# A change to a kernel

A Trainium2 kernel in Tile for eight cores. Each change is traced through the code before it is run; then its result is given, and at the end why.

## The inputs

From the reference program:

~~~python
D_MODEL = 2048
BATCH = 1
SEQ = 256
DEPTH = 1
GRID_W = 64
MIX_WIDTH = D_MODEL
NA_WIDTH = D_MODEL // 4
NA_HEAD_DIM = 64
NA_HEADS = NA_WIDTH // NA_HEAD_DIM
NA_WIN_ROWS = 8
NA_WIN_COLS = 16
RW_WIDTH = 3 * D_MODEL // 8
RW_HEAD_DIM = 64
RW_HEADS = RW_WIDTH // RW_HEAD_DIM
DECAY_LORA = 64
ICLR_LORA = 64
GATE_LORA = 128
RET_WIDTH = MIX_WIDTH - NA_WIDTH - RW_WIDTH
RET_HEAD_DIM = 128
RET_HEADS = RET_WIDTH // RET_HEAD_DIM
RET_CHUNK = 128
NA_IN_COLS = 3 * NA_WIDTH
RW_IN_COLS = 3 * RW_WIDTH + 2 * DECAY_LORA + 2 * ICLR_LORA + GATE_LORA
RET_IN_COLS = 4 * RET_WIDTH
IN_COLS = NA_IN_COLS + RW_IN_COLS + RET_IN_COLS
D_FF = 4 * D_MODEL
NORM_EPS = 1e-6
LNX_EPS = 64e-5
kernel_name = 'hybrid_natten_rwkv7_retention_encoder'
_drawn_inputs = setup_float32
def setup_float32(seed: int = 0) -> dict:
    key = jax.random.key(0)
    ks = jax.random.split(key, 24)
    f32 = jnp.float32
    def nrm(k, shape, scale):
        return jax.random.normal(k, shape, f32) * scale
    def gain(k, shape, base=1.0):
        return base + 0.05 * jax.random.normal(k, shape, f32)
    return {
        'x': nrm(ks[0], (BATCH, SEQ, D_MODEL), 1.0),
        'pre_mix_g': gain(ks[1], (DEPTH, D_MODEL)),
        'w_in': nrm(ks[2], (DEPTH, D_MODEL, IN_COLS), D_MODEL ** -0.5),
        'na_rpb': nrm(ks[3], (DEPTH, NA_HEADS, 2 * NA_WIN_ROWS - 1, 2 * NA_WIN_COLS - 1), 0.5),
        'rw_mu_prev': jax.random.uniform(ks[4], (DEPTH, RW_IN_COLS), f32, 0.0, 0.5),
        'rw_mu_next': jax.random.uniform(ks[5], (DEPTH, RW_IN_COLS), f32, 0.0, 0.5),
        'rw_w0': jax.random.uniform(ks[6], (DEPTH, 2, RW_WIDTH), f32, -4.0, 1.0),
        'rw_w2': nrm(ks[7], (DEPTH, 2, DECAY_LORA, RW_WIDTH), 0.5 * DECAY_LORA ** -0.5),
        'rw_a0': nrm(ks[8], (DEPTH, 2, RW_WIDTH), 0.5),
        'rw_a2': nrm(ks[9], (DEPTH, 2, ICLR_LORA, RW_WIDTH), 0.5 * ICLR_LORA ** -0.5),
        'rw_k_k': gain(ks[10], (DEPTH, RW_WIDTH), 0.85),
        'rw_k_a': gain(ks[11], (DEPTH, RW_WIDTH), 1.0),
        'rw_r_k': nrm(ks[12], (DEPTH, RW_HEADS, RW_HEAD_DIM), 0.1),
        'rw_g2': nrm(ks[13], (DEPTH, GATE_LORA, RW_WIDTH), GATE_LORA ** -0.5),
        'rw_lnx_g': gain(ks[14], (DEPTH, RW_WIDTH)),
        'rw_lnx_b': nrm(ks[15], (DEPTH, RW_WIDTH), 0.02),
        'w_out': nrm(ks[16], (DEPTH, MIX_WIDTH, D_MODEL), MIX_WIDTH ** -0.5),
        'post_mix_g': gain(ks[17], (DEPTH, D_MODEL)),
        'pre_mlp_g': gain(ks[18], (DEPTH, D_MODEL)),
        'w_up': nrm(ks[19], (DEPTH, D_MODEL, D_FF), D_MODEL ** -0.5),
        'w_down': nrm(ks[20], (DEPTH, D_FF, D_MODEL), D_FF ** -0.5),
        'post_mlp_g': gain(ks[21], (DEPTH, D_MODEL)),
    }
def setup_float32(seed=0):
    import zlib
    import numpy as np
    out = dict(_drawn_inputs(seed))
    spreads = {}
    factors = {'rw_w2': 2.84, 'rw_k_k': 4.04, 'rw_lnx_b': 5.356}
    for name, (base, spread) in spreads.items():
        noise = np.random.default_rng([zlib.crc32(name.encode()), seed]).standard_normal(out[name].shape)
        drawn = base * np.exp(spread * noise) if base else spread * noise
        out[name] = __import__('jax').numpy.asarray(drawn.astype(out[name].dtype))
    for name, factor in factors.items():
        out[name] = (out[name] * factor).astype(out[name].dtype)
    return out
def setup_inputs():
    return {k: jnp.asarray(v).astype(jnp.bfloat16) for k, v in setup_float32(0).items()}
~~~

## The kernel

This version passes the check below. Parts that the changes do not touch are left out, as marked.

~~~python
import numpy as np
import ml_dtypes
from concourse import mybir
import concourse.bass as bass
AF = mybir.ActivationFunctionType
ALU = mybir.AluOpType
BF = mybir.dt.bfloat16
F32 = mybir.dt.float32
AX = mybir.AxisListType
RG = [list(range(8))]
EPS = 1e-6
LNX_EPS = 64e-5
# ... lines 13 to 19 left out
def _constants():
    p = np.arange(128)
    ident = np.eye(128, dtype=np.float32)
    s, t = p[:, None], p[None, :]
    tri = [
        (s <= t).astype(np.float32) - (s <= 63),
        (s < t).astype(np.float32) - (s <= 63),
        (s >= t).astype(np.float32) - (s >= 64),
        (s > t).astype(np.float32) - (s >= 64),
    ]
# ... lines 30 to 37 stand in the diff
        swap[2 * i, 2 * i + 1] = 1
    mst = [(s < t).astype(np.float32), (s > t).astype(np.float32)]
    c = np.arange(64)
    st = np.clip(c - 8, 0, 48)
    ok = (c[None, :] >= st[:, None]) & (c[None, :] < st[:, None] + 16)
# ... lines 43 to 49 stand in the diff
    cf = np.concatenate([ident, ones, np.cos(ang), np.sin(ang)], axis=1).astype(np.float32)
    m = np.arange(256)
    dist = np.abs(m[:, None] - m[None, :])
    dm = []
    for h in range(6):
# ... lines 55 to 74 stand in the diff
    ) as dp:
        mx_cm = tc.sbuf_pool(name="mx", bufs=1)
        mx = mx_cm.__enter__()
        def bank(name):
            return pp.tile([128, 512], F32, tag="bank", name=name)
        def bankb(name):
            return pp.tile([128, 1024], BF, tag="bank", name=name)
        negh = sb.tile([128, 256], F32, name="negh")
        G.memset(negh[:], -0.5)
        def rsq(o, i, n):
            G.tensor_tensor(out=o, in0=i, in1=negh[:, 0:n], op=ALU.pow)
        x_sb = mx.tile([128, 2, 2048], BF, name="x_sb")
# ... lines 87 to 99 stand in the diff
            return sb.tile(shape, BF, name=name, tag="w4k", bufs=16)
# ... lines 101 to 153 stand in the diff
        wout = ins["w_out"][0]
        SY.dma_start(out=wo_t[:], in_=wout[bass.ds(p6 * 128 + 1280, 128), :])
        SY.dma_start(out=wo_n[:], in_=wout[bass.ds(pid * 64, 64), :])
        SY.dma_start(out=wo_w[:], in_=wout[bass.ds(p6 * 128 + 512, 128), :])
        wup = [wtile(f"wup{q}", [128, 2, 1024]) for q in range(8)]
        wupr = ins["w_up"][0].rearrange("(k p) f -> p k f", p=128)
        for q in range(8):
# ... lines 161 to 179 stand in the diff
        sinT = cf[:, 512:768]
        gT = sb.tile([128, 64], F32, name="gT")
        g0T = mx.tile([128, 16], F32, name="g0T")
        pg = bankb("pg")
        T.transpose(pg[:, 0:16], rows_g[0:16, :], ident[0:16, 0:16])
        V.tensor_copy(g0T[:], pg[:, 0:16])
        pT = mx.tile([128, 21], F32, name="pT")
# ... lines 187 to 189 left out
        hT = mx.tile([128, 16, 256], BF, name="hT")
        ms = mx.tile([128, 2], F32, name="ms")
        junk = mx.tile([128, 2048], BF, name="junk", tag="jk")
        rst = mx.tile([128, 2], F32, name="rst")
        for t in range(2):
# ... lines 195 to 200 stand in the diff
                k = 4 * q + j
                for t in range(2):
                    T.transpose(
                        px[:, 256 * j + 128 * t : 256 * j + 128 * t + 128], x_sb[:, t, 128 * k : 128 * k + 128], ident
# ... lines 205 to 210 left out
        rsb = mx.tile([128, 256], F32, name="rsb")
# ... lines 212 to 216 left out
        V.tensor_copy(rsb[:], pr[:, 0:256])
        c0 = mx.tile([128, 6], F32, name="c0")
        G.tensor_tensor(out=c0[:], in0=pT[:, 0:6], in1=pT[:, 6:12], op=ALU.add)
# ... lines 220 to 228 stand in the diff
            ps = bank("pz")
            for k in range(16):
                T.matmul(ps[0:m, 0:256], lhsT=w[:, k, lo : lo + m], rhs=hT[:, k, :], start=(k == 0), stop=(k == 15))
            return ps
        def shifted(j, w, lo):
            ps = zproj(w, lo, 128)
            V.tensor_tensor(out=zp[:, j, 1:257], in0=ps[:, 0:256], in1=rsb[:], op=ALU.mult)
            po = bank("pshift")
# ... lines 237 to 253 stand in the diff
                T.matmul(
                    pw[:, o : o + 128], lhsT=thw[:, 128 * c : 128 * c + 128], rhs=w2z[:, d, :], start=False,
                    stop=True, skip_group_check=True,
                )
        thw2 = mx.tile([128, 512], F32, name="thw2")
        S.activation(out=thw2[:], in_=pw[:], func=AF.Tanh, scale=0.5)
# ... lines 260 to 281 left out
        G.tensor_tensor(out=ssc[:], in0=wend[:, :, 0], in1=wend[:, :, 1], op=ALU.mult)
        po = shifted(4, wl, 128)
# ... lines 284 to 289 left out
        G.tensor_scalar(out=a0h[:], in0=pT[:, 14:16], scalar1=0.5, scalar2=None, op0=ALU.mult)
# ... lines 291 to 294 left out
        V.tensor_scalar(out=ahn[:], in0=tha[:], scalar1=-0.5, scalar2=-0.5, op0=ALU.mult, op1=ALU.add)
        kah = mx.tile([128, 2], F32, name="kah")
        G.tensor_scalar(out=kah[:, 0:1], in0=pT[:, 17:18], scalar1=0.5, scalar2=None, op0=ALU.mult)
        G.tensor_scalar(out=kah[:, 1:2], in0=pT[:, 17:18], scalar1=-0.5, scalar2=1.0, op0=ALU.mult, op1=ALU.add)
        kdm = mx.tile([128, 2, 256], BF, name="kdm")
        V.tensor_scalar(out=kdm[:], in0=tha[:], scalar1=kah[:, 0:1], scalar2=kah[:, 1:2], op0=ALU.mult, op1=ALU.add)
        po = shifted(1, wr[1], 0)
        kS = mx.tile([128, 256], BF, name="kS")
        sqk = mx.tile([128, 256], BF, name="sqk")
        S.copy(kS[:], po[:, 0:256])
        S.activation(out=sqk[:], in_=po[:, 0:256], func=AF.Square, scale=pT[:, 16:17])
# ... lines 306 to 317 stand in the diff
            return a.rearrange("p d c t -> p d (c t)")
        AR = mx.tile([128, 2, 2, 2, 128], BF, name="AR")
        B = mx.tile([128, 2, 2, 128], BF, name="B")
        K = mx.tile([128, 2, 2, 128], BF, name="K")
        kd = mx.tile([128, 2, 256], BF, name="kd")
# ... lines 323 to 327 left out
        V.tensor_tensor(out=nb[:], in0=bc2(kkn[:]), in1=ahn[:], op=ALU.mult)
        V.tensor_tensor(out=f2(B[:]), in0=nb[:], in1=f2(WV[:]), op=ALU.mult)
        V.tensor_tensor(out=kd[:], in0=bc2(kS[:]), in1=kdm[:], op=ALU.mult)
        V.tensor_tensor(out=f2(K[:]), in0=kd[:], in1=f2(WV[:]), op=ALU.mult)
        po = shifted(0, wr[0], 0)
        rS = mx.tile([128, 256], BF, name="rS")
# ... lines 334 to 336 left out
        po = shifted(2, wr[2], 0)
        vS = mx.tile([128, 256], BF, name="vS")
# ... lines 339 to 354 left out
        for h in range(2):
# ... lines 356 to 374 left out
            for d in range(2):
                V.tensor_tensor(
                    out=L[h][:, d], in0=pl[:, 256 * d : 256 * d + 256].rearrange("p (c t) -> p c t", c=2),
                    in1=mst[1 - d].unsqueeze(1).broadcast_to([128, 2, 128]), op=ALU.mult,
                )
        for h in range(2):
# ... lines 381 to 386 stand in the diff
                        rhs=AR[hs, d, c].rearrange("p e t -> p (e t)"), start=True, stop=True,
                    )
                pkv = pk[:].rearrange("p (c e t) -> p c e t", c=2, e=2)
                S.copy(MAK[h][:, d], pkv[:, :, 0, :])
# ... lines 391 to 393 left out
        TT = [None, None]
        pT_acc = [None, None]
        for h in range(2):
            t0 = mx.tile([128, 2, 2, 128], BF, name=f"TT{h}", bufs=2, tag=f"TT{h}")
            V.tensor_tensor(
                out=t0[:].rearrange("p d c t -> p (d c) t"), in0=LT[h][:].rearrange("p d c t -> p (d c) t"),
                in1=ident.unsqueeze(1).broadcast_to([128, 4, 128]), op=ALU.add,
            )
            TT[h] = t0
            pT_acc[h] = bank(f"pTa{h}")
# ... lines 404 to 409 stand in the diff
                    d, c = q // 2, q % 2
# ... lines 411 to 427 left out
                t1 = mx.tile([128, 2, 2, 128], BF, name=f"TT{h}", bufs=2, tag=f"TT{h}")
# ... lines 429 to 435 left out
        for d in range(2):
            c1 = d
            T.transpose(pn[:, 256 * d : 256 * d + 128], B[:, d, c1, :], ident)
            T.transpose(pn[:, 256 * d + 128 : 256 * d + 256], K[:, d, c1, :], ident)
        BKn = mx.tile([128, 2, 2, 128], BF, name="BKn")
        S.copy(BKn[:].rearrange("p d e f -> p (d e f)"), pn[:, 0:512])
# ... lines 442 to 455 stand in the diff
        T.matmul(pS[:, 0:128], lhsT=zer, rhs=ident, start=True, stop=True, skip_group_check=True)
        for i, (h, d) in enumerate(HD):
# ... lines 458 to 463 stand in the diff
                out=S0[:, d, :], in0=pS[:, 64 * d : 64 * d + 64], scalar1=ssc[:, d : d + 1], scalar2=None, op0=ALU.mult
            )
        X2 = mx.tile([128, 4, 64], BF, name="X2")
        for h in range(2):
            hs = slice(64 * h, 64 * h + 64)
            px2 = bank("px2")
            T.matmul(px2[:, 0:128], lhsT=zer, rhs=ident, start=True, stop=True, skip_group_check=True)
            for d in range(2):
                c2 = 1 - d
                T.matmul(px2[:, 64 * d : 64 * d + 64], lhsT=MAK[h][:, d, c2, :], rhs=vch(c2, h), start=False, stop=False, skip_group_check=True)
# ... lines 474 to 483 stand in the diff
        for h in range(2):
            hs = slice(64 * h, 64 * h + 64)
            py = bank("py")
            T.matmul(py[hs, 0:256], lhsT=zer[:, 0:64], rhs=hT[:, 0, :], start=True, stop=True, skip_group_check=True)
# ... lines 488 to 494 left out
            for d in range(2):
                i = 2 * h + d
                c2 = 1 - d
# ... lines 498 to 521 stand in the diff
        S.activation(out=sqy[:], in_=pyc[:, 0:256], func=AF.Square)
# ... lines 523 to 630 stand in the diff
        xoT = sb.tile([128, 16, 32], F32, name="xoT")
# ... lines 632 to 637 left out
        for j2 in range(8):
            po = bank("po")
# ... lines 640 to 651 left out
            src = po[:].rearrange("p (e s t) -> p e s t", e=2, s=8)
            dst = snd1[:, :, 2 * j2 : 2 * j2 + 2, :].rearrange("p s e t -> p e s t")
            (V.tensor_copy if j2 % 2 == 0 else S.copy)(dst, src)
        def a2a(dst, src):
            with tc.collective(replica_groups=RG, shared_outs=[dst], sems=1) as cc:
                (recv,) = cc.sems
                inc = cc.remote_dma_broadcast_einops(dst, src, remote_sem=recv, rearrange="R P S F -> S P R F")
                cc.wait_inc(recv, inc, acquire=[dst])
        def ag(dst, src):
            with tc.collective(replica_groups=RG, shared_outs=[dst], sems=1) as cc:
                (recv,) = cc.sems
                inc = cc.remote_dma_broadcast_einops(dst, src, remote_sem=recv, repeat="R p f -> S p R f")
                cc.wait_inc(recv, inc, acquire=[dst])
# ... lines 665 to 670 stand in the diff
            return gT[:, 16 * i : 16 * i + 16].unsqueeze(2).broadcast_to([128, 16, 32])
# ... lines 672 to 679 left out
        for s in range(8):
            T.matmul(pY[:], lhsT=ident, rhs=rcv1[:, s].rearrange("p j t -> p (j t)"), start=(s == 0), stop=(s == 7))
        sq1 = ff.tile([128, 16, 32], BF, name="sq1")
        S.activation(out=sq1[:].rearrange("p j t -> p (j t)"), in_=pY[:], func=AF.Square)
        yg = ff.tile([128, 16, 32], F32, name="yg")
# ... lines 685 to 692 stand in the diff
        h2 = ff.tile([128, 16, 32], BF, name="h2")
        V.tensor_tensor(out=h2[:], in0=x1[:], in1=bg(2), op=ALU.mult)
# ... lines 695 to 697 left out
        S.activation(out=sq2[:], in_=x1[:], func=AF.Square)
        pm2 = sumsq(sq2, "pm2")
        s2 = ff.tile([128, 32], F32, name="s2")
        V.tensor_scalar(out=s2[:], in0=pm2[:, 0:32], scalar1=1.0 / 2048, scalar2=EPS, op0=ALU.mult, op1=ALU.add)
# ... lines 702 to 725 left out
        V.tensor_tensor(out=us[:], in0=v3(pU[:]), in1=bt(s2[:]), op=ALU.mult)
        sq3 = ff.tile([128, 16, 32], BF, name="sq3")
        S.activation(out=sq3[:], in_=us[:], func=AF.Square)
# ... lines 729 to 736 stand in the diff
        V.tensor_tensor(out=xf[:].rearrange("p g c t -> p c g t"), in0=cg(us[:]), in1=cg(x1[:]), op=ALU.add)
        pf = bankb("pf")
        for g in range(4):
            T.transpose(pf[:, 128 * g : 128 * g + 128], xf[:, g].rearrange("p c t -> p (c t)"), ident)
# ... lines 741 to 748 left out
~~~

## The check

Each version is built for the chip and then run in the instruction-level simulator with its race detector on. The run must end, and the outputs must be finite and agree with the reference within bounds. A version can fail by a data race, a semaphore race, a deadlock, NaN or inf, wrong values, a read of memory that it has not written, or a refusal by the build. The simulator fills memory that was never written with NaN and refuses most reads of bytes that still belong to an earlier tile. Tile gives a tile its slot at its first write; tiles of one tag take their slots in the order in which the code first writes them, while other ready work may be reordered; a deadlock over slots is found when the kernel is built. The race detector takes semaphore waits and drains, with what follows from them, as order. Queue order serves between TensorE's matmuls and transposes, except in the row-tile case below; on another engine it does not order a compute instruction's write after an earlier compute instruction's read, whatever the distance. It also counts as data races, when nothing orders them, two engines on one PSUM bank and 32-partition quadrant, reads included; two matmuls from different row tiles of one tiling mode into one bank and quadrant; and two Pool instructions in which different Q7 cores both read or both write the same 16 partitions, the cores being counted from each operand's start partition. A wait on an engine's compute instruction covers its earlier compute instructions. Most reads of SBUF or PSUM bytes last written under another tensor's name are refused, padding included.

## Change 1, to the kernel above

~~~diff
--- before.py
+++ after.py
@@ -30,8 +30,10 @@
     ones = np.ones((128, 128), np.float32)
     blk = ((s // 64) == (t // 64)).astype(np.float32)
     center = ident - blk / 64
-    e0 = np.zeros((128, 128), np.float32)
-    e0[0, :] = 1
+    e0 = np.zeros((128, 2, 128), np.float32)
+    e0[12, 0, :] = 1
+    e0[13, 1, :] = 1
+    e0 = e0.reshape(128, 256)
     swap = np.zeros((128, 128), np.float32)
     for i in range(64):
         swap[2 * i + 1, 2 * i] = -1
@@ -43,7 +45,7 @@
     wm = np.where(ok, 0.0, -30000.0).astype(np.float32)
     wm = np.tile(wm, (2, 4))
     cb = np.concatenate(
-        [ident] + tri + [ones, blk, blk / 64, center, e0, swap] + mst + [np.zeros((128, 128), np.float32), wm], axis=1
+        [ident] + tri + [ones, blk, blk / 64, center, e0, swap] + mst + [wm], axis=1
     ).astype(ml_dtypes.bfloat16)
     theta = 1.0 / (10000.0 ** np.linspace(0.0, 1.0, 64))
     ang = np.arange(256)[None, :] * np.repeat(theta, 2)[:, None]
@@ -55,20 +57,18 @@
         lg = np.log(1.0 - 2.0 ** (-5.0 - h))
         d = np.exp(dist * lg) * 128.0 ** -0.5
         dm.append(d.reshape(2, 128, 256).transpose(1, 0, 2).reshape(128, 512))
-    dm = np.stack(dm).astype(ml_dtypes.bfloat16)
+    dm = np.stack([dm[i % 6] for i in range(8)])
     fl = np.zeros((8, 128, 1), np.float32)
     fl[:6] = 1.0
-    return cb, cf, dm, fl
+    dm = np.concatenate([dm, fl], axis=2).astype(ml_dtypes.bfloat16)
+    return cb, cf, dm
 def kernel(tc, ins, outs):
     nc = tc.nc
     out = outs[0]
-    cb_np, cf_np, dm_np, fl_np = _constants()
+    cb_np, cf_np, dm_np = _constants()
     cb_d = nc.inline_tensor(cb_np, name="k_cb")
     cf_d = nc.inline_tensor(cf_np, name="k_cf")
     dm_d = nc.inline_tensor(dm_np, name="k_dm")
-    fl_d = nc.inline_tensor(fl_np, name="k_fl")
-    pid = nc.sync.partition_id()
-    p6 = nc.sync.snap(pid % 6)
     V, S, G, T, SY = nc.vector, nc.scalar, nc.gpsimd, nc.tensor, nc.sync
     with tc.sbuf_pool(name="sb", bufs=1) as sb, tc.psum_pool(name="ps", bufs=8) as pp, tc.tile_pool(
         name="dr", bufs=1, space=bass.MemoryType.DRAM
@@ -87,13 +87,21 @@
         xr = ins["x"][0].rearrange("(t p) f -> p t f", p=128)
         cb = sb.tile([128, cb_np.shape[1]], BF, name="cb")
         cf = sb.tile([128, 768], F32, name="cf")
+        def lnrs(o, i, sc, e):
+            S.activation(out=o, in_=i, func=AF.Ln, scale=sc, bias=epsc[:, e : e + 1])
+            S.activation(out=o, in_=o, func=AF.Exp, scale=-0.5)
         rows_g = sb.tile([64, 128], BF, name="rows_g")
         rows_p = mx.tile([21, 128], BF, name="rows_p")
         SY.dma_start(out=x_sb[:, 0, :], in_=xr[:, 0, :])
         S.dma_start(out=cb[:], in_=cb_d[:, :])
         S.dma_start(out=rows_g[0:16, :], in_=ins["pre_mix_g"][0].rearrange("(k p) -> k p", p=128))
         SY.dma_start(out=x_sb[:, 1, :], in_=xr[:, 1, :])
-        S.dma_start(out=cf[:], in_=cf_d[:, :])
+        pid = SY.partition_id()
+        p6 = SY.snap(pid % 6)
+        pidS = S.partition_id()
+        p6S = S.snap(pidS % 6)
+        pidG = G.partition_id()
+        p6G = G.snap(pidG % 6)
         win = ins["w_in"][0].rearrange("(k p) f -> p k f", p=128)
         wl = mx.tile([128, 16, 384], BF, name="wl")
         def wtile(name, shape):
@@ -101,53 +109,52 @@
         wr = [wtile(f"wr{j}", [128, 16, 128]) for j in range(3)]
         wt = [wtile(f"wt{j}", [128, 16, 128]) for j in range(4)]
         wn = [mx.tile([128, 16, 64], BF, name=f"wn{j}") for j in range(3)]
-        for kk in range(2):
-            SY.dma_start(out=wl[:, 8 * kk : 8 * kk + 8, :], in_=win[:, 8 * kk : 8 * kk + 8, 3840:4224])
         mup, mun = ins["rw_mu_prev"][0], ins["rw_mu_next"][0]
         for a, r in ((mup, 0), (mun, 6)):
-            SY.dma_start(out=rows_p[r : r + 3, :], in_=a[0:2304].rearrange("(j f) -> j f", j=3)[:, bass.ds(p6 * 128, 128)])
             S.dma_start(out=rows_p[r + 3 : r + 6, :], in_=a[2304:2688].rearrange("(j f) -> j f", j=3))
-        SY.dma_start(out=rows_p[12:14, :], in_=ins["rw_w0"][0][:, bass.ds(p6 * 128, 128)])
-        SY.dma_start(out=rows_p[14:16, :], in_=ins["rw_a0"][0][:, bass.ds(p6 * 128, 128)])
-        for n, r in (("rw_k_k", 16), ("rw_k_a", 17), ("rw_lnx_g", 18), ("rw_lnx_b", 19)):
-            SY.dma_start(out=rows_p[r : r + 1, :], in_=ins[n][:, bass.ds(p6 * 128, 128)])
-        SY.dma_start(out=rows_p[20:21, :], in_=ins["rw_r_k"].rearrange("a h d -> a (h d)")[:, bass.ds(p6 * 128, 128)])
-        fl = sb.tile([128, 1], F32, name="fl")
-        SY.dma_start(out=fl[:], in_=fl_d[bass.ds(pid, 1), :, :].rearrange("a p o -> (a p) o"))
+            S.dma_start(out=rows_p[r : r + 3, :], in_=a[0:2304].rearrange("(j f) -> j f", j=3)[:, bass.ds(p6S * 128, 128)])
+        S.dma_start(out=rows_p[12:14, :], in_=ins["rw_w0"][0][:, bass.ds(p6S * 128, 128)])
+        S.dma_start(out=rows_p[14:16, :], in_=ins["rw_a0"][0][:, bass.ds(p6S * 128, 128)])
+        for n, r in (("rw_k_k", 16), ("rw_k_a", 17)):
+            S.dma_start(out=rows_p[r : r + 1, :], in_=ins[n][:, bass.ds(p6S * 128, 128)])
+        S.dma_start(out=cf[:], in_=cf_d[:, :])
+        for n, r in (("rw_lnx_g", 18), ("rw_lnx_b", 19)):
+            G.dma_start(out=rows_p[r : r + 1, :], in_=ins[n][:, bass.ds(p6G * 128, 128)])
+        G.dma_start(out=rows_p[20:21, :], in_=ins["rw_r_k"].rearrange("a h d -> a (h d)")[:, bass.ds(p6G * 128, 128)])
         w2z = mx.tile([128, 2, 128], BF, name="w2z")
         a2z = mx.tile([128, 2, 128], BF, name="a2z")
-        w0z = mx.tile([128, 2, 128], BF, name="w0z")
-        G.memset(w2z[:], 0.0)
-        G.memset(a2z[:], 0.0)
-        G.memset(w0z[:], 0.0)
+        V.memset(w2z[:], 0.0)
+        V.memset(a2z[:], 0.0)
         for d in range(2):
-            SY.dma_start(out=w2z[64 * d : 64 * d + 64, d, :], in_=ins["rw_w2"][0][d][:, bass.ds(p6 * 128, 128)])
-            SY.dma_start(out=a2z[64 * d : 64 * d + 64, d, :], in_=ins["rw_a2"][0][d][:, bass.ds(p6 * 128, 128)])
-        SY.dma_start(out=w0z[0:1, :, :], in_=ins["rw_w0"][:, :, bass.ds(p6 * 128, 128)])
-        for j, base in ((1, 2304), (0, 1536), (2, 3072)):
-            SY.dma_start(out=wr[j][:], in_=win[:, :, bass.ds(p6 * 128 + base, 128)])
+            G.dma_start(out=w2z[64 * d : 64 * d + 64, d, :], in_=ins["rw_w2"][0][d][:, bass.ds(p6G * 128, 128)])
+        for d in range(2):
+            G.dma_start(out=a2z[64 * d : 64 * d + 64, d, :], in_=ins["rw_a2"][0][d][:, bass.ds(p6G * 128, 128)])
         g2 = mx.tile([128, 128], BF, name="g2")
-        SY.dma_start(out=g2[:], in_=ins["rw_g2"][0][:, bass.ds(p6 * 128, 128)])
+        G.dma_start(out=g2[:], in_=ins["rw_g2"][0][:, bass.ds(p6G * 128, 128)])
+        rp = mx.tile([7, 128], BF, name="rp")
+        V.memset(rp[:], 0.0)
+        G.dma_start(out=rp[:, 48:79], in_=ins["na_rpb"][0][0][4:11, :])
+        scr = dp.tile([7, 64, 128], BF, name="scr")
+        G.dma_start(out=scr[:], in_=rp[:].unsqueeze(1).broadcast_to([7, 64, 128]))
         for n, r in (("post_mix_g", 16), ("pre_mlp_g", 32), ("post_mlp_g", 48)):
-            SY.dma_start(out=rows_g[r : r + 16, :], in_=ins[n][0].rearrange("(k p) -> k p", p=128))
-        for j in range(4):
-            SY.dma_start(out=wt[j][:], in_=win[:, :, bass.ds(p6 * 128 + (4224 + 768 * j), 128)])
-        dm = mx.tile([128, 512], BF, name="dm")
-        SY.dma_start(out=dm[:], in_=dm_d[bass.ds(p6, 1), :, :].rearrange("a p f -> (a p) f"))
-        for j in range(3):
-            SY.dma_start(out=wn[j][:], in_=win[:, :, bass.ds(pid * 64 + 512 * j, 64)])
-        rp = mx.tile([7, 128], BF, name="rp")
-        G.memset(rp[:], 0.0)
-        SY.dma_start(out=rp[:, 48:79], in_=ins["na_rpb"][0][0][4:11, :])
-        scr = dp.tile([7, 64, 128], BF, name="scr")
-        SY.dma_start(out=scr[:], in_=rp[:].unsqueeze(1).broadcast_to([7, 64, 128]))
+            G.dma_start(out=rows_g[r : r + 16, :], in_=ins[n][0].rearrange("(k p) -> k p", p=128))
         bias = mx.tile([128, 2, 256], BF, name="bias")
         for qt in range(2):
             for i2 in range(2):
                 i = 2 * qt + i2
                 base = scr[3 - i : 7 - i, 0, 63:127]
                 src = bass.AP(tensor=base.tensor, offset=base.offset, ap=[[127, 64], [8192, 4], [1, 64]])
-                SY.dma_start(out=bias[64 * i2 : 64 * i2 + 64, qt, :].rearrange("p (r c) -> p r c", r=4), in_=src)
+                G.dma_start(out=bias[64 * i2 : 64 * i2 + 64, qt, :].rearrange("p (r c) -> p r c", r=4), in_=src)
+        for kk in range(2):
+            SY.dma_start(out=wl[:, 8 * kk : 8 * kk + 8, :], in_=win[:, 8 * kk : 8 * kk + 8, 3840:4224])
+        for j, base in ((1, 2304), (0, 1536), (2, 3072)):
+            SY.dma_start(out=wr[j][:], in_=win[:, :, bass.ds(p6 * 128 + base, 128)])
+        dm = mx.tile([128, 513], BF, name="dm")
+        SY.dma_start(out=dm[:], in_=dm_d[bass.ds(pid, 1), :, :].rearrange("a p f -> (a p) f"))
+        for j in (3, 0, 1, 2):
+            SY.dma_start(out=wt[j][:], in_=win[:, :, bass.ds(p6 * 128 + (4224 + 768 * j), 128)])
+        for j in range(3):
+            SY.dma_start(out=wn[j][:], in_=win[:, :, bass.ds(pid * 64 + 512 * j, 64)])
         wo_n = sb.tile([64, 2048], BF, name="wo_n")
         wo_w = mx.tile([128, 2048], BF, name="wo_w")
         wo_t = mx.tile([128, 2048], BF, name="wo_t")
@@ -161,19 +168,21 @@
             SY.dma_start(out=wup[q][:], in_=wupr[:, 2 * q : 2 * q + 2, :])
         wdn = [wtile(f"wdn{q}", [128, 2048]) for q in range(8)]
         wdnr = ins["w_down"][0].rearrange("(k p) f -> p k f", p=128)
-        for q in range(8):
-            SY.dma_start(out=wdn[q][:], in_=wdnr[:, q, :])
         ident = cb[:, 0:128]
         TIE = [cb[:, 128:384], cb[:, 384:640]]
         ones = cb[:, 640:768]
         blk = cb[:, 768:896]
         blk64 = cb[:, 896:1024]
         cen = cb[:, 1024:1152]
-        e0 = cb[:, 1152:1280]
-        swp = cb[:, 1280:1408]
-        mst = [cb[:, 1408:1536], cb[:, 1536:1664]]
-        zer = cb[:, 1664:1792]
+        e0 = cb[:, 1152:1408]
+        swp = cb[:, 1408:1536]
+        mst = [cb[:, 1536:1664], cb[:, 1664:1792]]
         wmask = cb[:, 1792:2048]
+        zer = sb.tile([128, 128], BF, name="zer")
+        V.memset(zer[:], 0.0)
+        epsc = sb.tile([128, 2], F32, name="epsc")
+        V.memset(epsc[:, 0:1], EPS)
+        V.memset(epsc[:, 1:2], LNX_EPS)
         identf = cf[:, 0:128]
         onesf = cf[:, 128:256]
         cosT = cf[:, 256:512]
@@ -195,6 +204,8 @@
             S.activation(out=junk[:], in_=x_sb[:, t, :], func=AF.Square, scale=2048.0 ** -0.5, accum_out=ms[:, t : t + 1])
         G.tensor_scalar(out=ms[:], in0=ms[:], scalar1=EPS, scalar2=None, op0=ALU.add)
         rsq(rst[:], ms[:], 2)
+        xo = mx.tile([32, 2048], BF, name="xo", tag="jk")
+        G.dma_start(out=xo[:], in_=ins["x"][0][bass.ds(pidG * 32, 32), :])
         for q in range(4):
             px = bankb(f"px{q}")
             for j in range(4):
@@ -220,9 +231,9 @@
         G.tensor_scalar(out=c0[:], in0=c0[:], scalar1=-1.0, scalar2=1.0, op0=ALU.mult, op1=ALU.add)
         dgs = mx.tile([128, 6, 3, 128], BF, name="dgs")
         for j in (3, 4, 1, 0, 2, 5):
-            G.tensor_scalar(out=dgs[:, j, 0, :], in0=ident, scalar1=c0[:, j : j + 1], scalar2=None, op0=ALU.mult)
-            G.tensor_scalar(out=dgs[:, j, 1, :], in0=ident, scalar1=pT[:, j : j + 1], scalar2=None, op0=ALU.mult)
-            G.tensor_scalar(out=dgs[:, j, 2, :], in0=ident, scalar1=pT[:, 6 + j : 7 + j], scalar2=None, op0=ALU.mult)
+            V.tensor_scalar(out=dgs[:, j, 0, :], in0=ident, scalar1=c0[:, j : j + 1], scalar2=None, op0=ALU.mult)
+            V.tensor_scalar(out=dgs[:, j, 1, :], in0=ident, scalar1=pT[:, j : j + 1], scalar2=None, op0=ALU.mult)
+            V.tensor_scalar(out=dgs[:, j, 2, :], in0=ident, scalar1=pT[:, 6 + j : 7 + j], scalar2=None, op0=ALU.mult)
         zp = mx.tile([128, 6, 258], BF, name="zp")
         V.memset(zp[:], 0.0)
         def zproj(w, lo, m):
@@ -237,17 +248,166 @@
             for i, o in enumerate((1, 0, 2)):
                 T.matmul(po[:, 0:256], lhsT=dgs[:, j, i, :], rhs=zp[:, j, o : o + 256], start=(i == 0), stop=(i == 2))
             return po
+        fl = sb.tile([128, 1], F32, name="fl")
+        G.tensor_copy(fl[:], dm[:, 512:513])
+        mixT = sb.tile([128, 256], BF, name="mixT")
+        mixN = sb.tile([64, 256], BF, name="mixN")
+        gate = mx.tile([128, 256], F32, name="gate")
+        bl = mx.tile([128, 256], F32, name="bl")
+        def zprojg(w, lo, m):
+            ps = bank("pz")
+            for k in range(16):
+                T.matmul(ps[0:m, 0:256], lhsT=w[:, k, lo : lo + m], rhs=hT[:, k, :], start=(k == 0), stop=(k == 15))
+                if k % 8 == 7:
+                    yield
+            return ps
+        def shiftedg(j, w, lo):
+            ps = yield from zprojg(w, lo, 128)
+            V.tensor_tensor(out=zp[:, j, 1:257], in0=ps[:, 0:256], in1=rsb[:], op=ALU.mult)
+            yield
+            po = bank("pshift")
+            for i, o in enumerate((1, 0, 2)):
+                T.matmul(po[:, 0:256], lhsT=dgs[:, j, i, :], rhs=zp[:, j, o : o + 256], start=(i == 0), stop=(i == 2))
+            return po
+        def gatef():
+            kds = mx.tile([128, 256], BF, name="kds")
+            G.tensor_tensor(out=kds[:], in0=kd[:, 0, :], in1=kd[:, 1, :], op=ALU.add)
+            rk = mx.tile([128, 256], BF, name="rk")
+            V.scalar_tensor_tensor(out=rk[:], in0=rS[:], scalar=pT[:, 20:21], in1=kds[:], op0=ALU.mult, op1=ALU.mult)
+            pbo = bank("pbo")
+            T.matmul(pbo[:, 0:256], lhsT=blk, rhs=rk[:], start=True, stop=True)
+            V.tensor_tensor(out=bl[:], in0=pbo[:, 0:256], in1=vS[:], op=ALU.mult)
+            G.tensor_scalar(out=bl[:], in0=bl[:], scalar1=pT[:, 19:20], scalar2=None, op0=ALU.add)
+            po = yield from shiftedg(5, wl, 256)
+            yield
+            thg = mx.tile([128, 256], F32, name="thg")
+            S.activation(out=thg[:], in_=po[:, 0:256], func=AF.Tanh, scale=0.5)
+            sg = mx.tile([128, 256], BF, name="sg")
+            G.tensor_scalar(out=sg[:], in0=thg[:], scalar1=0.5, scalar2=0.5, op0=ALU.mult, op1=ALU.add)
+            yield
+            pga = bank("pga")
+            T.matmul(pga[:, 0:256], lhsT=g2[:], rhs=sg[:], start=True, stop=True)
+            S.activation(out=gate[:], in_=pga[:, 0:256], func=AF.Copy, scale=fl[:, 0:1])
+        def retf():
+            ps = yield from zprojg(wt[3], 0, 128)
+            gs = mx.tile([128, 256], F32, name="gs")
+            V.tensor_tensor(out=gs[:], in0=ps[:, 0:256], in1=rsb[:], op=ALU.mult)
+            gth = mx.tile([128, 256], F32, name="gth")
+            S.activation(out=gth[:], in_=gs[:], func=AF.Tanh, scale=0.5)
+            G.tensor_scalar(out=gth[:], in0=gth[:], scalar1=0.5, scalar2=0.5, op0=ALU.mult, op1=ALU.add)
+            G.tensor_tensor(out=gs[:], in0=gs[:], in1=gth[:], op=ALU.mult)
+            G.tensor_scalar(out=gs[:], in0=gs[:], scalar1=fl[:, 0:1], scalar2=None, op0=ALU.mult)
+            rot = []
+            for j in range(2):
+                ps = yield from zprojg(wt[j], 0, 128)
+                qs = mx.tile([128, 256], BF, name=f"rq{j}")
+                V.tensor_tensor(out=qs[:], in0=ps[:, 0:256], in1=rsb[:], op=ALU.mult)
+                yield
+                p2 = bank("p2")
+                T.matmul(p2[:, 0:256], lhsT=swp, rhs=qs[:], start=True, stop=True)
+                t1 = mx.tile([128, 256], F32, name=f"rt{j}")
+                t2 = mx.tile([128, 256], F32, name=f"ru{j}")
+                G.tensor_tensor(out=t1[:], in0=qs[:], in1=cosT, op=ALU.mult)
+                V.tensor_tensor(out=t2[:], in0=p2[:, 0:256], in1=sinT, op=ALU.mult)
+                ro = mx.tile([128, 256], BF, name=f"ro{j}")
+                G.tensor_tensor(out=ro[:], in0=t1[:], in1=t2[:], op=ALU.add)
+                rot.append(ro)
+            vt = mx.tile([128, 2, 128], BF, name="vt")
+            for t in range(2):
+                ps = bank("pvt")
+                for k in range(16):
+                    T.matmul(ps[:, 0:128], lhsT=hT[:, k, 128 * t : 128 * t + 128], rhs=wt[2][:, k, :], start=(k == 0), stop=(k == 15))
+                yield
+                S.activation(out=vt[:, t, :], in_=ps[:, 0:128], func=AF.Copy, scale=rst[:, t : t + 1])
+            sc = bank("sc")
+            for m in range(2):
+                T.matmul(sc[:, 256 * m : 256 * m + 256], lhsT=rot[1][:, 128 * m : 128 * m + 128], rhs=rot[0][:], start=True, stop=True)
+            yield
+            scS = mx.tile([128, 2, 256], BF, name="scS")
+            V.tensor_tensor(out=scS[:].rearrange("p m n -> p (m n)"), in0=sc[:], in1=dm[:, 0:512], op=ALU.mult)
+            yield
+            pO = bank("pO")
+            for m in range(2):
+                T.matmul(pO[:, 0:256], lhsT=vt[:, m, :], rhs=scS[:, m, :], start=(m == 0), stop=(m == 1))
+            oS = mx.tile([128, 256], F32, name="oS")
+            sqo = mx.tile([128, 256], BF, name="sqo")
+            S.activation(out=sqo[:], in_=pO[:, 0:256], func=AF.Square)
+            V.tensor_tensor(out=oS[:], in0=pO[:, 0:256], in1=gs[:], op=ALU.mult)
+            yield
+            pso = bank("pso")
+            T.matmul(pso[:, 0:256], lhsT=ones, rhs=sqo[:], start=True, stop=True)
+            ro_ = mx.tile([128, 256], F32, name="ro_")
+            lnrs(ro_[:], pso[:, 0:256], 1.0 / 128, 0)
+            G.tensor_tensor(out=mixT[:], in0=oS[:], in1=ro_[:], op=ALU.mult)
+        def naf():
+            bsum = mx.tile([128, 2, 256], BF, name="bsum")
+            G.tensor_tensor(out=bsum[:], in0=bias[:], in1=wmask.unsqueeze(1).broadcast_to([128, 2, 256]), op=ALU.add)
+            nqk = []
+            for j in range(2):
+                ps = yield from zprojg(wn[j], 0, 64)
+                qs = mx.tile([64, 256], BF, name=f"nq{j}")
+                V.scalar_tensor_tensor(
+                    out=qs[:], in0=ps[0:64, 0:256], scalar=0.125 if j == 0 else 1.0, in1=rsb[0:64, :], op0=ALU.mult, op1=ALU.mult
+                )
+                nqk.append(qs)
+            vn = mx.tile([128, 2, 64], BF, name="vn")
+            for t in range(2):
+                ps = bank("pvn")
+                for k in range(16):
+                    T.matmul(ps[:, 0:64], lhsT=hT[:, k, 128 * t : 128 * t + 128], rhs=wn[2][:, k, :], start=(k == 0), stop=(k == 15))
+                yield
+                S.activation(out=vn[:, t, :], in_=ps[:, 0:64], func=AF.Copy, scale=rst[:, t : t + 1])
+            PTn = mx.tile([128, 2, 256], BF, name="PTn")
+            nmx = mx.tile([128, 2], F32, name="nmx")
+            nsm = mx.tile([128, 2], F32, name="nsm")
+            nrs = mx.tile([128, 2], F32, name="nrs")
+            Pn = mx.tile([128, 2, 256], BF, name="Pn")
+            for qt in range(2):
+                ps = bank("pns")
+                T.matmul(ps[:, 0:256], lhsT=ident, rhs=bsum[:, qt, :], start=True, stop=False)
+                T.matmul(ps[:, 0:256], lhsT=nqk[0][:, 128 * qt : 128 * qt + 128], rhs=nqk[1][:], start=False, stop=True)
+                yield
+                V.tensor_reduce(out=nmx[:, qt : qt + 1], in_=ps[:, 0:256], axis=AX.X, op=ALU.max)
+                V.tensor_scalar(out=nmx[:, qt : qt + 1], in0=nmx[:, qt : qt + 1], scalar1=-1.0, scalar2=None, op0=ALU.mult)
+                S.activation(
+                    out=Pn[:, qt, :], in_=ps[:, 0:256], func=AF.Exp, bias=nmx[:, qt : qt + 1], accum_out=nsm[:, qt : qt + 1]
+                )
+                yield
+                V.reciprocal(nrs[:, qt : qt + 1], nsm[:, qt : qt + 1])
+                V.tensor_scalar(out=Pn[:, qt, :], in0=Pn[:, qt, :], scalar1=nrs[:, qt : qt + 1], scalar2=None, op0=ALU.mult)
+            yield
+            pt = bankb("pt")
+            for qt in range(2):
+                for kt in range(2):
+                    o = 256 * kt + 128 * qt
+                    T.transpose(pt[:, o : o + 128], Pn[:, qt, 128 * kt : 128 * kt + 128], ident)
+            S.copy(PTn[:].rearrange("p k q -> p (k q)"), pt[:, 0:512])
+            yield
+            pno = bank("pno")
+            for kt in range(2):
+                T.matmul(pno[0:64, 0:256], lhsT=vn[:, kt, :], rhs=PTn[:, kt, :], start=(kt == 0), stop=(kt == 1))
+            S.copy(mixN[:], pno[0:64, 0:256])
+        def fillers():
+            yield from gatef()
+            yield from retf()
+            yield from naf()
+        filler = fillers()
+        def fill(n=1):
+            for _ in range(n):
+                next(filler, None)
         po = shifted(3, wl, 0)
         thw = mx.tile([128, 256], BF, name="thw")
         S.activation(out=thw[:], in_=po[:, 0:256], func=AF.Tanh)
         pw = bank("pw")
-        first = T.matmul(
-            pw[:].rearrange("p (c f) -> p c f", c=2),
-            lhsT=e0,
-            rhs=w0z[:].rearrange("p d f -> p (d f)").unsqueeze(1).broadcast_to([128, 2, 256]),
-            start=True,
-            stop=True,
-        )
+        first = None
+        for c in range(2):
+            for d in range(2):
+                o = 256 * c + 128 * d
+                if first is None:
+                    first = T.matmul(pw[:, o : o + 128], lhsT=e0[0:21, 128 * d : 128 * d + 128], rhs=rows_p[:], start=True, stop=True, skip_group_check=True)
+                else:
+                    with tc.issue_after(first.ins):
+                        T.matmul(pw[:, o : o + 128], lhsT=e0[0:21, 128 * d : 128 * d + 128], rhs=rows_p[:], start=False, stop=True, skip_group_check=True)
         for c in range(2):
             for d in range(2):
                 o = 256 * c + 128 * d
@@ -306,12 +466,19 @@
         kkr = mx.tile([128, 256], BF, name="kkr")
         V.tensor_scalar(out=kkr[:], in0=kS[:], scalar1=pT[:, 16:17], scalar2=None, op0=ALU.mult)
         pss = bank("pss")
-        T.matmul(pss[:, 0:256], lhsT=blk, rhs=sqk[:], start=True, stop=True)
-        rn = mx.tile([128, 256], F32, name="rn")
-        V.tensor_scalar(out=rn[:], in0=pss[:, 0:256], scalar1=1e-24, scalar2=None, op0=ALU.max)
-        rsq(rn[:], rn[:], rn.shape[1])
+        for c in range(2):
+            T.matmul(pss[:, 2 * c : 2 * c + 2], lhsT=sqk[:, 128 * c : 128 * c + 128], rhs=blk[:, 0:128:64], start=True, stop=True)
+        rnc = mx.tile([128, 4], F32, name="rnc")
+        V.tensor_scalar(out=rnc[:], in0=pss[:, 0:4], scalar1=1e-24, scalar2=None, op0=ALU.max)
+        rsq(rnc[:], rnc[:], 4)
+        rnx = mx.tile([128, 2, 2, 64], BF, name="rnx")
+        V.tensor_copy(rnx[:].rearrange("p c h f -> p (c h) f"), rnc[:].unsqueeze(2).broadcast_to([128, 4, 64]))
+        prn = bank("prn")
+        for c in range(2):
+            T.matmul(prn[:, 128 * c : 128 * c + 128], lhsT=rnx[:, c].rearrange("p h f -> p (h f)"), rhs=ident, start=True, stop=True)
+        rn = prn[:, 0:256]
         kkn = mx.tile([128, 256], BF, name="kkn")
-        V.scalar_tensor_tensor(out=kkn[:], in0=kkr[:], scalar=-1.0, in1=rn[:], op0=ALU.mult, op1=ALU.mult)
+        V.scalar_tensor_tensor(out=kkn[:], in0=kkr[:], scalar=-1.0, in1=rn, op0=ALU.mult, op1=ALU.mult)
         def bc2(a):
             return a.unsqueeze(1).broadcast_to([128, 2, 256])
         def f2(a):
@@ -381,6 +548,7 @@
             hs = slice(64 * h, 64 * h + 64)
             for d in range(2):
                 pk = bank("pk")
+                fill()
                 for c in range(2):
                     T.matmul(
                         pk[:, 256 * c : 256 * c + 256], lhsT=K[hs, d, c, :],
@@ -404,6 +572,7 @@
             T.matmul(pT_acc[h][:], lhsT=ident, rhs=t0[:].rearrange("p d c t -> p (d c t)"), start=True, stop=True)
         for lev in range(6):
             for h in range(2):
+                fill()
                 last = lev == 5
                 pA = bank("pA")
                 for q in range(4):
@@ -442,14 +611,17 @@
         HD = [(h, d) for h in range(2) for d in range(2)]
         def vch(c, h):
             return Vn[:, c, 64 * h : 64 * h + 64]
+        fill()
         px1 = bank("px1")
         for i, (h, d) in enumerate(HD):
             T.matmul(px1[:, 64 * i : 64 * i + 64], lhsT=MAK[h][:, d, d, :], rhs=vch(d, h), start=True, stop=True)
+        fill()
         X1 = mx.tile([128, 4, 64], BF, name="X1")
         V.tensor_copy(X1[:].rearrange("p i f -> p (i f)"), px1[:, 0:256])
         pu1 = bank("pu1")
         for i, (h, d) in enumerate(HD):
             T.matmul(pu1[:, 64 * i : 64 * i + 64], lhsT=TT[h][:, d, d, :], rhs=X1[:, i, :], start=True, stop=True)
+        fill()
         U1 = mx.tile([128, 4, 64], BF, name="U1")
         V.tensor_copy(U1[:].rearrange("p i f -> p (i f)"), pu1[:, 0:256])
         pS = bank("pS")
@@ -458,6 +630,7 @@
             hs = slice(64 * h, 64 * h + 64)
             T.matmul(pS[hs, 64 * d : 64 * d + 64], lhsT=BKn[:, d, 1, hs], rhs=vch(d, h), start=False, stop=False, skip_group_check=True)
             T.matmul(pS[hs, 64 * d : 64 * d + 64], lhsT=BKn[:, d, 0, hs], rhs=U1[:, i, :], start=False, stop=True, skip_group_check=True)
+        fill()
         S0 = mx.tile([128, 2, 64], BF, name="S0")
         for d in range(2):
             V.tensor_scalar(
@@ -474,10 +647,12 @@
             for d in range(2):
                 c2 = 1 - d
                 T.matmul(px2[:, 64 * d : 64 * d + 64], lhsT=AR[hs, d, c2, 0, :], rhs=S0[hs, d, :], start=False, stop=True, skip_group_check=True)
+            fill()
             (V.tensor_copy if h == 0 else S.copy)(X2[:, 2 * h : 2 * h + 2, :].rearrange("p i f -> p (i f)"), px2[:, 0:128])
         pu2 = bank("pu2")
         for i, (h, d) in enumerate(HD):
             T.matmul(pu2[:, 64 * i : 64 * i + 64], lhsT=TT[h][:, d, 1 - d, :], rhs=X2[:, i, :], start=True, stop=True)
+        fill()
         U2 = mx.tile([128, 4, 64], BF, name="U2")
         V.tensor_copy(U2[:].rearrange("p i f -> p (i f)"), pu2[:, 0:256])
         yS = mx.tile([128, 256], BF, name="yS")
@@ -498,24 +673,7 @@
                 ymm(c2, S0[hs, d, :], AR[hs, d, c2, 1, :])
                 ymm(c2, U2[:, i, :], MBR[h][:, d, c2, :], stop=True)
             (V.tensor_copy if h == 0 else S.copy)(yS[hs, :], py[hs, 0:256])
-        kds = mx.tile([128, 256], BF, name="kds")
-        G.tensor_tensor(out=kds[:], in0=kd[:, 0, :], in1=kd[:, 1, :], op=ALU.add)
-        rk = mx.tile([128, 256], BF, name="rk")
-        V.scalar_tensor_tensor(out=rk[:], in0=rS[:], scalar=pT[:, 20:21], in1=kds[:], op0=ALU.mult, op1=ALU.mult)
-        pbo = bank("pbo")
-        T.matmul(pbo[:, 0:256], lhsT=blk, rhs=rk[:], start=True, stop=True)
-        bl = mx.tile([128, 256], F32, name="bl")
-        V.tensor_tensor(out=bl[:], in0=pbo[:, 0:256], in1=vS[:], op=ALU.mult)
-        G.tensor_scalar(out=bl[:], in0=bl[:], scalar1=pT[:, 19:20], scalar2=None, op0=ALU.add)
-        po = shifted(5, wl, 256)
-        thg = mx.tile([128, 256], F32, name="thg")
-        S.activation(out=thg[:], in_=po[:, 0:256], func=AF.Tanh, scale=0.5)
-        sg = mx.tile([128, 256], BF, name="sg")
-        G.tensor_scalar(out=sg[:], in0=thg[:], scalar1=0.5, scalar2=0.5, op0=ALU.mult, op1=ALU.add)
-        pga = bank("pga")
-        T.matmul(pga[:, 0:256], lhsT=g2[:], rhs=sg[:], start=True, stop=True)
-        gate = mx.tile([128, 256], F32, name="gate")
-        S.activation(out=gate[:], in_=pga[:, 0:256], func=AF.Copy, scale=fl[:, 0:1])
+        fill(100)
         pyc = bank("pyc")
         T.matmul(pyc[:, 0:256], lhsT=cen, rhs=yS[:], start=True, stop=True)
         sqy = mx.tile([128, 256], BF, name="sqy")
@@ -523,108 +681,15 @@
         pvr = bank("pvr")
         T.matmul(pvr[:, 0:256], lhsT=blk64, rhs=sqy[:], start=True, stop=True)
         rv = mx.tile([128, 256], F32, name="rv")
-        V.tensor_scalar(out=rv[:], in0=pvr[:, 0:256], scalar1=LNX_EPS, scalar2=None, op0=ALU.add)
-        rsq(rv[:], rv[:], rv.shape[1])
+        lnrs(rv[:], pvr[:, 0:256], 1.0, 1)
         y1 = mx.tile([128, 256], F32, name="y1")
         V.scalar_tensor_tensor(out=y1[:], in0=pyc[:, 0:256], scalar=pT[:, 18:19], in1=rv[:], op0=ALU.mult, op1=ALU.mult)
         V.tensor_tensor(out=y1[:], in0=y1[:], in1=bl[:], op=ALU.add)
         mixW = sb.tile([128, 256], BF, name="mixW")
         V.tensor_tensor(out=mixW[:], in0=y1[:], in1=gate[:], op=ALU.mult)
-        rot = []
-        for j in range(2):
-            ps = zproj(wt[j], 0, 128)
-            qs = mx.tile([128, 256], BF, name=f"rq{j}")
-            V.tensor_tensor(out=qs[:], in0=ps[:, 0:256], in1=rsb[:], op=ALU.mult)
-            p2 = bank("p2")
-            T.matmul(p2[:, 0:256], lhsT=swp, rhs=qs[:], start=True, stop=True)
-            t1 = mx.tile([128, 256], F32, name=f"rt{j}")
-            t2 = mx.tile([128, 256], F32, name=f"ru{j}")
-            G.tensor_tensor(out=t1[:], in0=qs[:], in1=cosT, op=ALU.mult)
-            V.tensor_tensor(out=t2[:], in0=p2[:, 0:256], in1=sinT, op=ALU.mult)
-            ro = mx.tile([128, 256], BF, name=f"ro{j}")
-            G.tensor_tensor(out=ro[:], in0=t1[:], in1=t2[:], op=ALU.add)
-            rot.append(ro)
-        vt = mx.tile([128, 2, 128], BF, name="vt")
-        for t in range(2):
-            ps = bank("pvt")
-            for k in range(16):
-                T.matmul(ps[:, 0:128], lhsT=hT[:, k, 128 * t : 128 * t + 128], rhs=wt[2][:, k, :], start=(k == 0), stop=(k == 15))
-            S.activation(out=vt[:, t, :], in_=ps[:, 0:128], func=AF.Copy, scale=rst[:, t : t + 1])
-        ps = zproj(wt[3], 0, 128)
-        gs = mx.tile([128, 256], F32, name="gs")
-        V.tensor_tensor(out=gs[:], in0=ps[:, 0:256], in1=rsb[:], op=ALU.mult)
-        gth = mx.tile([128, 256], F32, name="gth")
-        S.activation(out=gth[:], in_=gs[:], func=AF.Tanh, scale=0.5)
-        G.tensor_scalar(out=gth[:], in0=gth[:], scalar1=0.5, scalar2=0.5, op0=ALU.mult, op1=ALU.add)
-        G.tensor_tensor(out=gs[:], in0=gs[:], in1=gth[:], op=ALU.mult)
-        G.tensor_scalar(out=gs[:], in0=gs[:], scalar1=fl[:, 0:1], scalar2=None, op0=ALU.mult)
-        sc = bank("sc")
-        for m in range(2):
-            T.matmul(sc[:, 256 * m : 256 * m + 256], lhsT=rot[1][:, 128 * m : 128 * m + 128], rhs=rot[0][:], start=True, stop=True)
-        scS = mx.tile([128, 2, 256], BF, name="scS")
-        V.tensor_tensor(out=scS[:].rearrange("p m n -> p (m n)"), in0=sc[:], in1=dm[:], op=ALU.mult)
-        pO = bank("pO")
-        for m in range(2):
-            T.matmul(pO[:, 0:256], lhsT=vt[:, m, :], rhs=scS[:, m, :], start=(m == 0), stop=(m == 1))
-        oS = mx.tile([128, 256], F32, name="oS")
-        sqo = mx.tile([128, 256], BF, name="sqo")
-        S.activation(out=sqo[:], in_=pO[:, 0:256], func=AF.Square)
-        V.tensor_tensor(out=oS[:], in0=pO[:, 0:256], in1=gs[:], op=ALU.mult)
-        pso = bank("pso")
-        T.matmul(pso[:, 0:256], lhsT=ones, rhs=sqo[:], start=True, stop=True)
-        ro_ = mx.tile([128, 256], F32, name="ro_")
-        V.tensor_scalar(out=ro_[:], in0=pso[:, 0:256], scalar1=1.0 / 128, scalar2=EPS, op0=ALU.mult, op1=ALU.add)
-        rsq(ro_[:], ro_[:], ro_.shape[1])
-        mixT = sb.tile([128, 256], BF, name="mixT")
-        G.tensor_tensor(out=mixT[:], in0=oS[:], in1=ro_[:], op=ALU.mult)
-        bsum = mx.tile([128, 2, 256], BF, name="bsum")
-        G.tensor_tensor(out=bsum[:], in0=bias[:], in1=wmask.unsqueeze(1).broadcast_to([128, 2, 256]), op=ALU.add)
-        nqk = []
-        for j in range(2):
-            ps = zproj(wn[j], 0, 64)
-            qs = mx.tile([64, 256], BF, name=f"nq{j}")
-            V.scalar_tensor_tensor(
-                out=qs[:], in0=ps[0:64, 0:256], scalar=0.125 if j == 0 else 1.0, in1=rsb[0:64, :], op0=ALU.mult, op1=ALU.mult
-            )
-            nqk.append(qs)
-        vn = mx.tile([128, 2, 64], BF, name="vn")
-        for t in range(2):
-            ps = bank("pvn")
-            for k in range(16):
-                T.matmul(ps[:, 0:64], lhsT=hT[:, k, 128 * t : 128 * t + 128], rhs=wn[2][:, k, :], start=(k == 0), stop=(k == 15))
-            S.activation(out=vn[:, t, :], in_=ps[:, 0:64], func=AF.Copy, scale=rst[:, t : t + 1])
-        PTn = mx.tile([128, 2, 256], BF, name="PTn")
-        nmx = mx.tile([128, 2], F32, name="nmx")
-        nsm = mx.tile([128, 2], F32, name="nsm")
-        nrs = mx.tile([128, 2], F32, name="nrs")
-        Pn = mx.tile([128, 2, 256], BF, name="Pn")
-        for qt in range(2):
-            ps = bank("pns")
-            T.matmul(ps[:, 0:256], lhsT=ident, rhs=bsum[:, qt, :], start=True, stop=False)
-            T.matmul(ps[:, 0:256], lhsT=nqk[0][:, 128 * qt : 128 * qt + 128], rhs=nqk[1][:], start=False, stop=True)
-            V.tensor_reduce(out=nmx[:, qt : qt + 1], in_=ps[:, 0:256], axis=AX.X, op=ALU.max)
-            V.tensor_scalar(out=nmx[:, qt : qt + 1], in0=nmx[:, qt : qt + 1], scalar1=-1.0, scalar2=None, op0=ALU.mult)
-            S.activation(
-                out=Pn[:, qt, :], in_=ps[:, 0:256], func=AF.Exp, bias=nmx[:, qt : qt + 1], accum_out=nsm[:, qt : qt + 1]
-            )
-            V.reciprocal(nrs[:, qt : qt + 1], nsm[:, qt : qt + 1])
-            V.tensor_scalar(out=Pn[:, qt, :], in0=Pn[:, qt, :], scalar1=nrs[:, qt : qt + 1], scalar2=None, op0=ALU.mult)
-        pt = bankb("pt")
-        for qt in range(2):
-            for kt in range(2):
-                o = 256 * kt + 128 * qt
-                T.transpose(pt[:, o : o + 128], Pn[:, qt, 128 * kt : 128 * kt + 128], ident)
-        S.copy(PTn[:].rearrange("p k q -> p (k q)"), pt[:, 0:512])
-        pno = bank("pno")
-        for kt in range(2):
-            T.matmul(pno[0:64, 0:256], lhsT=vn[:, kt, :], rhs=PTn[:, kt, :], start=(kt == 0), stop=(kt == 1))
-        mixN = sb.tile([64, 256], BF, name="mixN")
-        S.copy(mixN[:], pno[0:64, 0:256])
         pg2 = bankb("pg2")
         T.transpose(pg2[:, 0:64], rows_g[:], ident[0:64, 0:64])
         V.tensor_copy(gT[:], pg2[:, 0:64])
-        xo = mx.tile([32, 2048], BF, name="xo", tag="jk")
-        SY.dma_start(out=xo[:], in_=ins["x"][0][bass.ds(pid * 32, 32), :])
         pxo = bankb("pxo")
         for k in range(16):
             T.transpose(pxo[:, 32 * k : 32 * k + 32], xo[:, 128 * k : 128 * k + 128], ident[0:32, 0:32])
@@ -665,6 +730,8 @@
         def fl3(a):
             return a.rearrange("p s j t -> p s (j t)")
         a2a(fl3(rcv1[:]), fl3(snd1[:]))
+        for q in range(8):
+            S.dma_start(out=wdn[q][:], in_=wdnr[:, q, :])
         def bt(a):
             return a.unsqueeze(1).broadcast_to([128, 16, 32])
         def bg(i):
@@ -685,8 +752,7 @@
         V.tensor_tensor(out=yg[:], in0=v3(pY[:]), in1=bg(1), op=ALU.mult)
         pm = sumsq(sq1, "pm1")
         r1 = ff.tile([128, 32], F32, name="r1")
-        V.tensor_scalar(out=r1[:], in0=pm[:, 0:32], scalar1=1.0 / 2048, scalar2=EPS, op0=ALU.mult, op1=ALU.add)
-        rsq(r1[:], r1[:], r1.shape[1])
+        lnrs(r1[:], pm[:, 0:32], 1.0 / 2048, 0)
         x1 = ff.tile([128, 16, 32], F32, name="x1")
         V.tensor_tensor(out=yg[:], in0=yg[:], in1=bt(r1[:]), op=ALU.mult)
         V.tensor_tensor(out=x1[:], in0=yg[:], in1=xoT[:], op=ALU.add)
@@ -729,8 +795,7 @@
         V.tensor_tensor(out=us[:], in0=us[:], in1=bg(3), op=ALU.mult)
         pm3 = sumsq(sq3, "pm3")
         r3 = ff.tile([128, 32], F32, name="r3")
-        V.tensor_scalar(out=r3[:], in0=pm3[:, 0:32], scalar1=1.0 / 2048, scalar2=EPS, op0=ALU.mult, op1=ALU.add)
-        rsq(r3[:], r3[:], r3.shape[1])
+        lnrs(r3[:], pm3[:, 0:32], 1.0 / 2048, 0)
         V.tensor_tensor(out=us[:], in0=us[:], in1=bt(r3[:]), op=ALU.mult)
         xf = ff.tile([128, 4, 4, 32], BF, name="xf")
         cg = lambda a: a.rearrange("p (c g) t -> p c g t", g=4)
~~~

### Trace

1. The hunks, in the diff's order.
   - Constants: `e0` becomes [128, 256], the zero block leaves `cb`, and `dm` grows to [8, 128, 513] with `fl` as its last column.
   - `lnrs` is added.
   - `pid`/`p6` move, with S and G copies.
   - Parameter loads are split over the SY, S and G queues. `w0z` goes.
   - `wdn` loads move behind the first `a2a`, onto S.
   - `zer` and `epsc` become `sb` tiles.
   - `xo` (tag `jk`) is loaded early by G.
   - `dgs` moves from G to V.
   - `fl` is copied from `dm`. Gate, retention and attention code move into generators stepped by `fill()`, all on PSUM tag `bank` (8 slots).
   - `pw` is seeded from `rows_p`.
   - The key norm is computed per token in `rnc`, spread in `rnx` and transposed into `prn`.
   - `rv`, `ro_`, `r1` and `r3` use `lnrs`.

2. Constant columns. ident fills 0:128, tri 128:640, ones 640:768, blk 768:896, blk/64 896:1024, center 1024:1152, e0 1152:1408, swap 1408:1536, mst 1536:1792 and wm 1792:2048. Each new slice matches. `np.tile(wm, (2, 4))` turns 64×64 into 128×256, so the total stays 2048.

3. `dm`: eight [128, 512] blocks for `i % 6`, joined with (8, 128, 1) on axis 2, give (8, 128, 513). `dm_d[bass.ds(pid, 1)]` on core 7 takes block 1 and flag 0, as `p6` = 1 and `fl[7]` = 0 did. Ones and zeros are exact in bf16. `scS` reads `dm[:, 0:512]`.

4. Register ownership. SY transfers use `p6`/`pid`, S transfers `p6S`, and G transfers `p6G`/`pidG`. No printed line mixes them. The first printed uses of `pid` and `p6` follow the new definitions.

5. Is all of `rows_p` written before a matmul reads 21 partitions? Rows 0:3, 3:6, 6:9 and 9:12 come from the mu loop, then 12:14, 14:16, 16 and 17 on S, and 18, 19 and 20 on G. All 21 rows have a writer, so no NaN meets the zeros of `e0`.

6. `pw`. For d=0, `e0[0:21, 0:128]` has ones in row 12 only, so the output is row 12 of `rows_p`, `w0[0]`, on every token. For d=1 it is row 13.
   - Accumulation: (c,d)=(0,0) has `start=True` at columns 0:128 and clears the bank's bits. Columns 128, 256 and 384 use `start=False`, find clear bits and overwrite.
   - Could one of those run ahead of the clear? `with tc.issue_after(first.ins)` forbids it. Each `thw` matmul writes the same bytes as its own seed, so it follows that seed and adds.
   - Row tiles: the K=21 matmuls all start at partition 0, so they share one row tile. The K=128 ones are another tiling mode. The conflict rule concerns different row tiles of one mode.

7. Memsets and partial loads: `w2z`, `a2z` and `rp` are cleared by V, then written by G transfers. Tile orders these tracked writes. `scr` is written by G and read by four G transfers. The Trainium skill's DMA page says one queue does not order a dependent transfer, so a completion wait is needed; `scr` is a Tile DRAM tile and its accesses are tracked as before, whichever engine issues them.

8. `xo` with tag `jk`, bufs 1. `junk` is first written by the Square at t=0 and last written at t=1. `xo` is first written after that, and its DMA waits for two S instructions that need only `x_sb`. Nothing in that chain needs G's later work. No printed tile takes `jk` between there and `pxo`; some lines there are left out.

9. `w4k`, 16 slots: three `wr`, four `wt` and eight `wup` make 15, and `wdn0` makes 16. `wdn1` to `wdn7` need slots freed by `wr` and `wt`. Their readers are the projections, all emitted by `fill(100)`, before the collective. S waits on matmuls that need no `wdn`, so there is no cycle.

10. `zer` and `epsc`: V writes both in full. `lnrs` names `epsc` as a closure variable, and its first call lies in `retf`, run long after the assignment. Both sit in `sb`, so the last calls, after `mx` closes, still find them. Bias is [128, 1] fp32, the input is PSUM and the output SBUF, all legal for ScalarE. The inputs are sums of squares plus an eps, so Ln sees positive values, and exp(-0.5 ln v) equals v^-0.5.

11. Key norm. `blk[:, 0:128:64]` takes columns 0 and 64, the two head indicators. `pss[:, 2c:2c+2]` is [128 tokens, 2]. The second `start=True` clears bits but not data, and nothing accumulates there afterwards. `rnc` is clamped, then raised by G in SBUF.
    - `rnx` viewed as [128, 4, 64] matches the broadcast. With `ident` as rhs, prn[64h+f, 128c+t] = rnc[t, 2c+h], the right layout.
    - `kkn` reads one PSUM operand (`rn`) and SBUF `kkr`, within VectorE's limit of one PSUM tensor input.
    - Rounding to bf16 adds about 2^-9 relative error before `kkn`, which is bf16 anyway.

12. Does the filler read anything unwritten? The first `fill()` is inside the `pk` loop. `gatef` then reads `kd`, `rS`, `vS`, `pT` and `zp[:, 5]`, all emitted above that loop. `retf` and `naf` read `hT`, `rst`, `rsb`, `wt`, `wn`, `dm`, `bias` and `cf` slices, also earlier. The names `ps`, `po`, `t1` and `qs` are local to each generator, so the main loop's `t1` does not collide.

13. Bank slots. `pk = bank("pk")` stands before `fill()`, but a slot is taken at first write, so the filler's bank comes first and no order inverts.
    - First trip: the `pbo` and `pz` writes come first, `pz` is held half accumulated over the yield, then `pk`.
    - Middle trip (lev 2): `pT_acc` holds two, `pA` and its unprinted companions a few, the filler one.
    - Late trip: `px2` is held over a `fill()`, beside at most one or two filler banks.
    - Emission in code order is itself an executable order, and the printed live count stays under eight. Lines 411 to 427 and 442 onward are partly left out.

14. Does the filler finish? `gatef` yields 5 times, `retf` and `naf` about a dozen each, near 30. The scattered calls supply about 23 and `fill(100)` drains the rest. `gate`, `bl`, `mixT` and `mixN` are thus written before `y1`, `mixW` and the output projection.

15. New Pool work: `fl`'s copy starts at partition 0, as the neighbouring Pool operands do, so each Q7 core keeps its own 16 partitions. It waits for `dm` on SY, which needs nothing from G. `dgs` on V takes fp32 `[P, 1]` pointer scalars and SBUF operands, which is legal.

16. Space: `w0z` (512 B) and `rn` (1 KiB) leave, while `zer` (256 B), `rnx` (512 B), `epsc`, `rnc` and the wider `dm` add less. The total shrinks.

17. Weighing. No printed line leads to a failure. The riskiest new access is the seed of `pw` by four matmuls in one bank, closed by `with tc.issue_after(first.ins):`. Next come the interleaved banks, where the unprinted level loop leaves a small doubt about slots, and the `jk` slot. The forecast is a pass.

Verdict before the run: it passes the check (chance of passing: 82 in 100).

### Result

The version passed the check.

## Why change 1 passed

A near version deadlocked:

~~~text
concourse.bass_interp.DeadlockException: Deadlock detected!
Tile junk_230 (needed by I-232, InstActivation from kernel.py::206) is waiting for a slot of tag 'jk' of pool 'mx' (bufs=1); all of that tag's slots are held by xo_188.
Tile wdn1_207 (needed by I-1314, InstDMACopy from kernel.py::734) is waiting for a slot of tag 'w4k' of pool 'sb' (bufs=16); all of that tag's slots are held by wdn0_206, wr0_123, wr1_124, wr2_125, wt0_126, wt1_127, wt2_128, wt3_129, wup0_190, wup1_191, wup2_192, wup3_193, wup4_194, wup5_195, wup6_196, wup7_197.
If the tiles on a line above must be live at the same time, raise bufs= for their tag or give some of them another tag.
[cut]
~~~

From that version to this one:

~~~diff
--- before.py
+++ after.py
@@ -163,6 +163,4 @@
         SY.dma_start(out=wo_n[:], in_=wout[bass.ds(pid * 64, 64), :])
         SY.dma_start(out=wo_w[:], in_=wout[bass.ds(p6 * 128 + 512, 128), :])
-        xo = mx.tile([32, 2048], BF, name="xo", tag="jk")
-        SY.dma_start(out=xo[:], in_=ins["x"][0][bass.ds(pid * 32, 32), :])
         wup = [wtile(f"wup{q}", [128, 2, 1024]) for q in range(8)]
         wupr = ins["w_up"][0].rearrange("(k p) f -> p k f", p=128)
@@ -207,4 +205,6 @@
         G.tensor_scalar(out=ms[:], in0=ms[:], scalar1=EPS, scalar2=None, op0=ALU.add)
         rsq(rst[:], ms[:], 2)
+        xo = mx.tile([32, 2048], BF, name="xo", tag="jk")
+        G.dma_start(out=xo[:], in_=ins["x"][0][bass.ds(pidG * 32, 32), :])
         for q in range(4):
             px = bankb(f"px{q}")
~~~

The easiest place to break was the single slot of tag `jk` in pool `mx`, shared by `junk` and `xo`. The rule comes from the check: a tile takes its slot at its first write, and tiles of one tag are first written in code order.

Here `xo = mx.tile([32, 2048], BF, name="xo", tag="jk")` and its `G.dma_start` stand after `rsq(rst[:], ms[:], 2)`. Both Square activations that write `junk` therefore come first. They need only `x_sb`, nothing reads `junk` in the printed code, and the slot passes on.

The near version had the `xo` load ahead of `wup`, before `junk`. Its message says so: `junk_230` waits for `jk`, "held by xo_188". The readers of `xo` are the transposes into `pxo`, late in the code. That tile shares the eight slots of tag `bank` with earlier tiles such as `pvt`, whose release needs `rst`, which comes from the blocked activations; this return path is likely, as the message does not print it.

The second line, `wdn1_207` waiting for `w4k`, is likely a consequence. The readers of `wr` and `wt` never finish; the diff leaves the `wdn` lines alone, and they pass here.

On a chip. No chip run of this version is shown, and a pass in the simulator leaves that open.

The trace in hindsight. The forecast was right. Step 8 decided it: it places the first write of `xo` after both writes of `junk`, which need "only `x_sb`". Step 9 closes the other tag in the message: 3 + 4 + 8 = 15 tiles, `wdn0` is the 16th, and the seven slots of `wr` and `wt` serve `wdn1` to `wdn7`.

Recounted: 5 + 13 + 12 = 30 yields, 23 scattered `fill()` calls, 2048 columns in `cb`; 794 bytes added against 1536 removed.

Step 17 ranked the seed of `pw` above the `jk` slot, although the near run broke at `jk`. Step 13 rested on left-out lines for its count of live banks, and step 8 partly did; the pass settles both doubts.

To carry over. When a prefetch into a tile that shares a one-slot tag is moved earlier, check that its first write still follows the last access of the tag's previous tile; if it now comes before that tile, check that its late readers do not depend on the instructions that write that tile.
